# A change to a kernel

A Trainium2 kernel in Tile. Each change is traced through the code before it is run; then its result is given, and at the end why.

## The inputs

From the reference program:

~~~python
D_MODEL = 1024
BATCH = 1
SEQ = 128
DEPTH = 2
DEC_BATCH = 1
DEC_SEQ = 512
PAST_LEN = 128
GRID_W = 64
CHUNK = 64
H_A = 4
DK_A = 128
DV_A = 128
D_A = H_A * DV_A
H_B = 4
DK_B = 128
DV_B = 128
D_B = H_B * DV_B
D_MIX = D_A + D_B
D_FF = 2816
ROPE_BASE = 10000.0
EPS = 1e-6
GATE_FLOOR = 1e-12
IN_SIZES = [H_A * DK_A, H_A * DK_A, H_A * DK_A, D_A, D_A, H_B * DK_B, H_B * DK_B, D_B, D_B]
IN_OFFSETS = [int(v) for v in np.cumsum(IN_SIZES)[:-1]]
D_IN = int(sum(IN_SIZES))
kernel_name = "hybrid_hgrn2_retention_diffusion_step"
_drawn_inputs = setup_inputs
def setup_inputs(seed: int = 0) -> dict:
    key = jax.random.key(seed)
    ks = jax.random.split(key, 20)
    nrm = lambda k, shape, s: jax.random.normal(k, shape, jnp.float32) * s
    base_logit = jnp.log(2.0 ** (5.0 + jnp.arange(H_B, dtype=jnp.float32)) - 1.0)
    return {
        "x_prompt": nrm(ks[0], (BATCH, SEQ, D_MODEL), 1.0),
        "x_sample": nrm(ks[1], (DEC_BATCH, DEC_SEQ, D_MODEL), 1.0),
        "state_hgrn": nrm(ks[2], (DEC_BATCH, DEPTH, 2, H_A, DK_A, DV_A), 0.5),
        "state_ret": nrm(ks[3], (DEC_BATCH, DEPTH, 2, H_B, DK_B, DV_B), 0.5),
        "c": nrm(ks[4], (DEC_BATCH, D_MODEL), 1.0),
        "c_ctx": nrm(ks[5], (D_MODEL,), 1.0),
        "ada_w": nrm(ks[6], (DEPTH, D_MODEL, 6 * D_MODEL), 0.5 * D_MODEL ** -0.5),
        "ada_b": nrm(ks[7], (DEPTH, 6 * D_MODEL), 0.02),
        "norm_mix": 1.0 + nrm(ks[8], (DEPTH, D_MODEL), 0.05),
        "norm_ffn": 1.0 + nrm(ks[9], (DEPTH, D_MODEL), 0.05),
        "w_in": nrm(ks[10], (DEPTH, D_MODEL, D_IN), D_MODEL ** -0.5),
        "hgrn_lb_logits": nrm(ks[11], (DEPTH, 2, H_A * DK_A), 1.0),
        "hgrn_norm": 1.0 + nrm(ks[12], (DEPTH, D_A), 0.05),
        "ret_decay_logit": base_logit[None, None, :] + nrm(ks[13], (DEPTH, 2, H_B), 0.1),
        "ret_norm": 1.0 + nrm(ks[14], (DEPTH, D_B), 0.05),
        "w_out": nrm(ks[15], (DEPTH, D_MIX, D_MODEL), D_MIX ** -0.5),
        "w_up": nrm(ks[16], (DEPTH, D_MODEL, 2 * D_FF), D_MODEL ** -0.5),
        "w_down": nrm(ks[17], (DEPTH, D_FF, D_MODEL), D_FF ** -0.5),
        "norm_final": 1.0 + nrm(ks[18], (D_MODEL,), 0.05),
    }
def setup_inputs(seed=0):
    import zlib
    import numpy as np
    out = dict(_drawn_inputs(seed))
    spreads = {}
    factors = {'state_hgrn': 8.0, 'hgrn_norm': 5.598, 'ret_norm': 5.716, 'norm_ffn': 3.683}
    for name, (base, spread) in spreads.items():
        noise = np.random.default_rng([zlib.crc32(name.encode()), seed]).standard_normal(out[name].shape)
        drawn = base * np.exp(spread * noise) if base else spread * noise
        out[name] = __import__('jax').numpy.asarray(drawn.astype(out[name].dtype))
    for name, factor in factors.items():
        out[name] = (out[name] * factor).astype(out[name].dtype)
    return out
~~~

## The kernel

This version passes the check below. Parts that the changes do not touch are left out, as marked.

~~~python
import math
from contextlib import ExitStack, contextmanager
import numpy as np
import concourse.bass as bass
import concourse.tile as tile
from concourse import mybir
from concourse._compat import with_exitstack
F32 = mybir.dt.float32
F32R = mybir.dt.float32r
I32 = mybir.dt.int32
AF = mybir.ActivationFunctionType
ALU = mybir.AluOpType
AX = mybir.AxisListType
P = 128
DM = 1024
KT = DM // P
NT = 5
TOK = NT * P
HALF = TOK // 2
# ... lines 20 to 26 left out
OFF = {n: i * 512 for i, n in enumerate(["qa", "zf", "zb", "ia", "ga", "qb", "kb", "vb", "gb"])}
RAW_BUFS = 3
W_BUFS = 4
B_BUFS = 13
CH = (11, 11)
LATE = "r2"
LIM = (1, 1)
ORDER = ["h0", "a0", "h1", "b0", "r0", "h2", "r1", "a1", "b1", "r2", "h3", "r3"]
# ... lines 35 to 40 stand in the diff
PR_SPLIT = 0
PR_ADA = 0
PR_SCAN = 0
PE_SCAN = 0
PE_ADA = 0
# ... lines 46 to 53 left out
ADP_BUFS = 2
def view(t, off, dims):
    return bass.AP(t.tensor, t.offset + off, [list(t.ap[0])] + [list(d) for d in dims])
class Stream:
    def __init__(self, net, slots):
# ... lines 59 to 93 stand in the diff
            self.pump()
class PE:
    def __init__(self, net):
        self.net, self.off = net, 0
    def matmul(self, *a, **k):
        with self.net.prio(self.off):
            self.net.nc.tensor.matmul(*a, **k)
    def transpose(self, *a, **k):
        with self.net.prio(self.off):
            self.net.nc.tensor.transpose(*a, **k)
class Net:
    def __init__(self, ctx, tc, a, o):
        self.tc, self.nc, self.a, self.o = tc, tc.nc, a, o
        pool = lambda n, b, **k: ctx.enter_context(tc.tile_pool(name=n, bufs=b, **k))
        self.const = pool("const", 1)
        self.hTp = pool("hTp", 1)
        self.Bp = pool("Bp", B_BUFS)
        self.onp = pool("onp", 4)
        self.rawp = pool("rawp", RAW_BUFS)
        self.whp = pool("whp", W_BUFS)
        self.wlp = pool("wlp", W_BUFS)
        self.adp = pool("adp", ADP_BUFS)
# ... lines 116 to 121 left out
        self.acc = {}
# ... lines 123 to 126 left out
    def prio(self, off):
        if off == 0:
            yield
        else:
            p = self.tc.cur_priority
            self.tc.cur_priority = p - off
            yield
            self.tc.cur_priority = p + (self.tc.cur_priority - (p - off))
    def B(self, name, dt=F32):
        return self.Bp.tile([P, 1280], dt, tag="B", name=name)
    def ON(self, name, dt=F32):
        return self.onp.tile([P, 1280], dt, tag="on", name=name)
    def ps(self, name):
        return self.psp.tile([P, 1024], F32, tag="ps", name=name)
    def sm(self, name, n):
        return self.smp.tile([P, n], F32, tag="sm%d" % n, name=name)
# ... lines 143 to 170 left out
    def setup(self):
        nc, a = self.nc, self.a
        C = self.const
        self.x = C.tile([P, NT, DM], F32, name="x")
        self.ident = C.tile([P, P], F32, name="ident")
        self.onesr = C.tile([P, P], F32R, name="onesr")
        self.mask = C.tile([P, 5, P], I32, name="mask")
        self.rope = C.tile([P, 2, 512], F32, name="rope")
        self.ncol = C.tile([P, 8], F32, name="ncol")
        self.Dm = C.tile([P, DEPTH, NH, P], F32, name="Dm")
        self.cols = C.tile([P, 64], F32, name="cols")
        self.adab = C.tile([P, 96], F32, name="adab")
        self.lbc = C.tile([P, 2, 8], F32, name="lbc")
        self.oml = C.tile([P, 2, 8], F32, name="oml")
        self.gt = C.tile([P, 5, 16], F32, name="gt")
        self.hp = C.tile([P, 16], F32, name="hp")
# ... lines 187 to 219 stand in the diff
        nc.tensor.transpose(pt[:, :64], R1[:64, :P], self.ident[:64, :64])
        nc.tensor.transpose(pt[:, 128:224], R1[:96, P:2 * P], self.ident[:96, :96])
        nc.vector.tensor_copy(self.cols, pt[:, :64])
        nc.vector.tensor_copy(self.adab, pt[:, 128:224])
    def setup_lb(self):
        nc = self.nc
        V = nc.vector
        L0, L1 = self.cols[:, 48:56], self.cols[:, 56:64]
        m = self.sm("m", 8)
        V.tensor_tensor(m, L0, L1, op=ALU.max)
        d = self.sm("d", 16)
        V.tensor_tensor(d[:, :8], L0, m, op=ALU.subtract)
# ... lines 232 to 237 stand in the diff
        p = self.sm("p", 16)
        V.tensor_tensor(p[:, :8], e[:, :8], s, op=ALU.mult)
        V.tensor_tensor(p[:, 8:], e[:, 8:], s, op=ALU.mult)
        V.tensor_tensor(p[:, 8:], p[:, 8:], p[:, :8], op=ALU.add)
        for l in range(2):
            V.tensor_tensor(self.lbc[:, l], p[:, 8 * l:8 * l + 8], p[:, :8], op=ALU.subtract)
            V.tensor_scalar(self.lbc[:, l], self.lbc[:, l], 0.0, 1.0, op0=ALU.max, op1=ALU.min)
            V.tensor_scalar(self.oml[:, l], self.lbc[:, l], -1.0, 1.0, op0=ALU.mult, op1=ALU.add)
# ... lines 246 to 263 stand in the diff
        nc.gpsimd.tensor_tensor(u, self.ep, na, op=ALU.pow)
        yield
        z = self.sm("z", 16)
        V.tensor_scalar(z, u, 2.0, None, op0=ALU.add)
        V.reciprocal(z, z)
        V.tensor_tensor(z, z, u, op=ALU.mult)
        lg = self.const.tile([P, 16], F32, name="lg")
        w = self.const.tile([P, 3, 16], F32, name="w")
        V.tensor_tensor(w[:, 0], z, z, op=ALU.mult)
        K = 9
        V.tensor_scalar(w[:, 1], w[:, 0], 1.0 / (2 * K + 1), 1.0 / (2 * K - 1), op0=ALU.mult, op1=ALU.add)
        for k in range(K - 1, 0, -1):
            V.tensor_tensor(w[:, 1], w[:, 1], w[:, 0], op=ALU.mult)
            V.tensor_scalar(w[:, 1], w[:, 1], 1.0 / (2 * k - 1), None, op0=ALU.add)
        V.tensor_tensor(w[:, 1], w[:, 1], z, op=ALU.mult)
        V.tensor_scalar(w[:, 2], nx, 0.0, None, op0=ALU.max)
        V.scalar_tensor_tensor(w[:, 1], w[:, 1], 2.0, w[:, 2], op0=ALU.mult, op1=ALU.add)
        V.tensor_scalar(lg, w[:, 1], -1.0, None, op0=ALU.mult)
        for n in range(5):
            V.tensor_scalar(self.gt[:, n], lg, self.ncol[:, n:n + 1], None, op0=ALU.mult)
        yield
        t = self.ON("dmt")
        nc.scalar.activation(self.gt, self.gt, AF.Exp)
        for l in range(DEPTH):
            for h in range(NH):
                cf, cb = l * 8 + h, l * 8 + 4 + h
                u = t[:, 512 * (h % 2):512 * (h % 2) + 512]
                nc.scalar.activation(u[:, 0:128], dtri[:, 0:128], AF.Exp, scale=lg[:, cf:cf + 1])
                nc.scalar.activation(u[:, 128:256], dtri[:, 128:256], AF.Exp, scale=lg[:, cb:cb + 1])
# ... lines 293 to 298 stand in the diff
            a["x_sample"].rearrange("b (n p) d -> (b n) p d", p=P)[t - 1]
        self.nc.sync.dma_start(out=self.x[:, t], in_=src)
    def mod_fin(self, l, m, kts):
        V = self.nc.vector
        base = 48 * l + 24 * m
        k0, k1 = kts
        for c in range(2):
            G, S = self.modc[:, l, m, 0, c, k0:k1], self.modc[:, l, m, 1, c, k0:k1]
            V.tensor_tensor(S, S, self.adab[:, base + k0:base + k1], op=ALU.add)
            V.tensor_tensor(G, G, self.adab[:, base + 8 + k0:base + 8 + k1], op=ALU.add)
            ng = self.cols[:, 16 * m + 8 * l + k0:16 * m + 8 * l + k1]
# ... lines 310 to 382 stand in the diff
        for k in range(KT):
            w = self.adp.tile([P, 512], F32, tag="ad", name="adw")
            nc.sync.dma_start(out=w, in_=a["ada_w"][l, k * P:(k + 1) * P, col:col + 512])
            for c in range(2):
# ... lines 387 to 393 stand in the diff
        yield from sink(acc)
    def ada_cols(self, l, m, alloc):
        nc = self.nc
        for which in (1, 0):
            for hf in range(2):
                def sink(acc):
                    yield
                    pc = self.ps("pc")
                    for j in range(8):
                        self.pe.transpose(pc[:, j * P:(j + 1) * P], acc[:, j * P:(j + 1) * P], self.ident)
                    nc.vector.tensor_reduce(self.modc[:, l, m, 1 - which, :, hf * 4:hf * 4 + 4],
                                            pc.rearrange("p (c k n) -> p c k n", c=2, k=4), axis=AX.X, op=ALU.add)
                    yield
                yield from self.ada_chunk(l, 3072 * m + which * 1024 + hf * 512, alloc, sink)
        self.mod_fin(l, m, (0, 8))
    def ada_gate(self, l, m, alloc, out):
        nc, a = self.nc, self.a
        col0 = 3072 * m + 2048
        for c in range(2):
            g = alloc("gate")
            src = a["ada_b"][l, col0:col0 + 1024]
            nc.sync.dma_start(out=g[:, :1024], in_=bass.AP(src.tensor, src.offset, [[0, P], [1, 1024]]))
            out.append(g)
        for hf in range(2):
# ... lines 418 to 431 left out
    def sq(self, t, c0, n, slot, junk):
        self.nc.scalar.activation(junk[:, :n], self.x[:, t, c0:c0 + n], AF.Square,
                                  accum_out=self.ssq[:, t, slot:slot + 1])
    def rstd(self, t, parts):
        nc = self.nc
        ss = self.ssq[:, t, 0:1]
        if parts > 1:
            tot = self.sm("tot", 1)
            nc.vector.tensor_reduce(tot, self.ssq[:, t, 0:parts], axis=AX.X, op=ALU.add)
            ss = tot
        ms = self.sm("ms", 1)
        nc.vector.tensor_scalar(ms, ss, 1.0 / DM, EPS, op0=ALU.mult, op1=ALU.add)
        rs = self.sm("rs", 1)
        nc.gpsimd.tensor_tensor(rs, ms, self.hp[:, :1], op=ALU.pow)
        return rs
    def norm_a(self, t, alloc, parts=1):
        nc = self.nc
        xn = alloc("xn")
        if parts == 1:
            self.sq(t, 0, DM, 0, xn)
        rs = self.rstd(t, parts)
        nc.vector.tensor_scalar(xn[:, :DM], self.x[:, t], rs, None, op0=ALU.mult)
        return xn
    def norm_b(self, t, xn):
        pt = self.ps("pt")
        for k in range(KT):
            self.nc.tensor.transpose(pt[:, k * P:(k + 1) * P], xn[:, k * P:(k + 1) * P], self.ident)
        return pt
    def norm_c(self, t, src, l, m, ks=(0, KT)):
        nc = self.nc
        k0, k1 = ks
        km = (k0 + k1) // 2 if k1 - k0 < 8 else KM[m]
        c = 0 if t == 0 else 1
        full = self.ON("full")
        fv = full[:, :DM].rearrange("p (k n) -> p k n", k=KT)
        sv = src[:, :DM].rearrange("p (k n) -> p k n", k=KT)
        G, S = self.modc[:, l, m, 0, c], self.modc[:, l, m, 1, c]
        hi, lo = self.hT[:, 0, :, t * P:(t + 1) * P], self.hT[:, 1, :, t * P:(t + 1) * P]
        for k in range(k0, km):
            nc.scalar.activation(fv[:, k], sv[:, k], AF.Identity, bias=S[:, k:k + 1], scale=G[:, k:k + 1])
        bc = lambda v: v[:, km:k1].unsqueeze(2).to_broadcast([P, k1 - km, P])
        nc.vector.tensor_tensor(fv[:, km:k1], sv[:, km:k1], bc(G), op=ALU.mult)
        nc.vector.tensor_tensor(fv[:, km:k1], fv[:, km:k1], bc(S), op=ALU.add)
        nc.scalar.copy(hi[:, k0:k1], fv[:, k0:k1])
# ... lines 476 to 487 stand in the diff
            o = pss[u][:, 512 - cut + sl.start:512 - cut + sl.stop]
            for k in range(k0, k1):
                h_hi, h_lo = self.hT[:, 0, k, sl], self.hT[:, 1, k, sl]
# ... lines 491 to 505 stand in the diff
            if mid is not None and i == PUMPI:
                self.W.pump()
            if hf == 1 and k1 == KT:
                self.W.done()
                evacs[u](pss[u][:, 512 - cut:512 - cut + TOK].rearrange("p (a b) -> p a b", a=2))
            yield 5.1e-3 * (TOK - cut if hf else cut)
    def as_(self, ksrc, nslots, groups, evac, pump=True):
        slots = self.W.take(nslots)
        ks = [(s, j) for s, (hi, lo) in enumerate(slots) for j in range(hi.shape[1])]
        mm = self.nc.tensor.matmul
        nk = len(ks)
        for g in groups:
            ps = self.ps("ga")
            for gi, t in enumerate(g):
                o = ps[:, 256 * gi:256 * gi + 256]
                for i, (s, j) in enumerate(ks):
                    hi, lo = slots[s]
                    a_hi, a_lo = ksrc(i, t)
                    mm(o, a_hi, hi[:, j], start=i == 0, stop=False)
                    mm(o, a_hi, lo[:, j], start=False, stop=False)
                    mm(o, a_lo, hi[:, j], start=False, stop=i == nk - 1)
# ... lines 527 to 544 left out
    def hgrn_gemm(self, l, h, first, mid, lim):
        nc = self.nc
        st = {}
        F = st["F"] = self.B("F").rearrange("p (d t) -> p d t", d=2)
        KK = st["KK"] = self.B("KK").rearrange("p (d t) -> p d t", d=2)
        def gate(di, fd, kd):
            lb = self.lbc[:, l, 4 * di + h:4 * di + h + 1]
            om = self.oml[:, l, 4 * di + h:4 * di + h + 1]
            def evac(ps):
                v3 = lambda x: x.rearrange("p (a b) -> p a b", a=2)
                nc.scalar.activation(v3(F[:, fd]), ps, AF.Sigmoid)
                nc.scalar.activation(v3(KK[:, kd]), ps, AF.Sigmoid, scale=-1.0)
                nc.scalar.activation(F[:, fd], F[:, fd], AF.Identity, bias=lb, scale=om)
                nc.scalar.mul(KK[:, kd], KK[:, kd], om)
            return evac
        if not first:
            yield from self.ws(gate(0, 1, 0))
            yield from self.ws(gate(1, 0, 1))
            while len(self.chains) > lim:
                self.step("scan")
        QS = st["QS"] = self.B("QS").rearrange("p (d t) -> p d t", d=2)
        def evq(ps):
            q = QS[:, 0].rearrange("p (a b) -> p a b", a=2)
# ... lines 568 to 574 stand in the diff
    def hgrn_chain(self, l, h, st, vref, on):
        nc = self.nc
        V = nc.vector
        F, KK, QS = st["F"], st["KK"], st["QS"]
        V.tensor_scalar(F, F, FLOOR, None, op0=ALU.max)
        V.tensor_tensor(QS[:, 1], KK[:, 0], KK[:, 1], op=ALU.add)
        QQ = self.B("QQ").rearrange("p (d t) -> p d t", d=2)
        V.tensor_tensor(QQ, F, QS[:, 0:1].to_broadcast([P, 2, TOK]), op=ALU.mult)
        yield
        A = self.B("A")
        A5 = A[:, :TOK].rearrange("p (i t) -> p i t", i=NT)
        def lview(b):
            return [[2 * b, TOK // (2 * b)], [TOK + b, 2], [1, b]]
        def xcopy(b):
            X = self.B("X")
            xd = [[2 * b, TOK // (2 * b)], [b, 2], [1, b]]
            nc.scalar.copy(view(X, 0, xd), view(QQ, 0, lview(b)))
            nc.scalar.copy(view(X, TOK, xd), view(KK, 0, lview(b)))
            return X
        pd = self.ps("pd")
        for i in range(NT):
# ... lines 596 to 600 left out
        for lev in range(7):
# ... lines 602 to 613 left out
            V.tensor_tensor(fa, fa, view(F, b, [[TOK, 2], [2 * b, tb]]), op=ALU.mult)
            p5 = pl[:, :TOK].rearrange("p (i t) -> p i t", i=NT)
            if b < 32:
                V.copy_predicated(A5, self.mask[:, lev:lev + 1].to_broadcast([P, NT, P]), p5)
            else:
                for s0 in range(0, P, b):
                    t0 = s0 ^ b
                    nc.scalar.copy(A5[s0:s0 + b, :, t0:t0 + b], p5[s0:s0 + b, :, t0:t0 + b])
            yield
        T128 = self.smp.tile([P, 2, NT], F32, tag="t128", name="T128")
        V.tensor_copy(T128, view(F, 0, [[TOK, 2], [P, NT]]))
        S = self.B("S")
        S8 = S[:, :1024].rearrange("p (d j n) -> p d j n", d=2, j=4)
        nc.sync.dma_start(out=S8[:, :, 0], in_=self.a["state_hgrn"][0, l, :, h].rearrange("d k v -> k d v"))
        pk = self.ps("pk")
        order = [(0, 0), (0, 1), (0, 2), (0, 3), (1, 0), (1, 4), (1, 3), (1, 2)]
        for j, (d, i) in enumerate(order):
            self.pe.transpose(pk[:, j * P:(j + 1) * P], KK[:, d, i * P:(i + 1) * P], self.ident)
# ... lines 632 to 637 stand in the diff
            self.pe.matmul(pu[:, j * P:(j + 1) * P], kT[:, j * P:(j + 1) * P], v5[:, i, hc:hc + P],
                             start=True, stop=True)
# ... lines 640 to 645 stand in the diff
            self.pe.matmul(o, A5[:, i], v5[:, i, hc:hc + P], start=True, stop=i == 0)
            if i:
                self.pe.matmul(o, QQ[:, 1, i * P:(i + 1) * P], S8[:, 0, i - 1], start=False, stop=False)
                self.pe.matmul(o, QQ[:, 0, i * P:(i + 1) * P], S8[:, 1, 4 - i], start=False, stop=True)
        yield
        self.head_out(po[:, :TOK], A[:, TOK:], on, hc)
    def states(self, S, S8, pu, oname, l, h, dec):
        nc = self.nc
        for j in range(3):
            for d in range(2):
                i = (j + 1) if d == 0 else (4 - j)
                nc.vector.scalar_tensor_tensor(S8[:, d, j + 1], S8[:, d, j], dec(d, i),
                                               pu[:, (4 * d + j + 1) * P:(4 * d + j + 2) * P],
                                               op0=ALU.mult, op1=ALU.add)
        so = S[:, 1024:1280].rearrange("p (d n) -> p d n", d=2)
        nc.scalar.copy(so, pu.rearrange("p (d j n) -> p d j n", d=2, j=4)[:, :, 0])
        nc.scalar.dma_start(out=self.o[oname][0, l, :, h].rearrange("d k v -> k d v"), in_=so)
    def head_out(self, src, junk, on, hc):
        nc = self.nc
        ss = self.sm("hs", 16)
        for i in range(NT):
# ... lines 667 to 672 left out
    def ret_gemm(self, l, h):
        nc = self.nc
        QR = self.B("QR").rearrange("p (d t) -> p d t", d=2)
        for d in range(2):
            def evac(ps, d=d):
                o = QR[:, d].rearrange("p (a b) -> p a b", a=2)
                if d == 0:
                    nc.scalar.copy(o, ps)
                else:
                    nc.scalar.mul(o, ps, float(np.float32(P ** -0.5)))
            yield from self.ws(evac)
        return QR
    def ret_chain(self, l, h, QR, vref, on):
        nc = self.nc
        V = nc.vector
        SW = self.B("SW")
        sw = SW[:, :1024].rearrange("p (d t) -> p d t", d=2)
        for q in range(4):
            s = q ^ 1
            nc.scalar.copy(sw[32 * q:32 * q + 32], QR[32 * s:32 * s + 32, :, P:])
        Cb = self.rope[:, 0:1].to_broadcast([P, 2, 512])
        Sb = self.rope[:, 1:2].to_broadcast([P, 2, 512])
        qs = QR[:, :, P:]
        V.tensor_tensor(qs, qs, Cb, op=ALU.mult)
# ... lines 697 to 702 stand in the diff
        for i in range(NT):
            self.pe.matmul(pa[:, i * P:(i + 1) * P], QR[:, 1, i * P:(i + 1) * P], QR[:, 0, i * P:(i + 1) * P],
                             start=True, stop=True)
        V.tensor_tensor(A5, pa[:, :TOK].rearrange("p (i t) -> p i t", i=NT),
                        self.Dm[:, l, h:h + 1].to_broadcast([P, NT, P]), op=ALU.mult)
        S = self.B("Sr")
        S8 = S[:, :1024].rearrange("p (d j n) -> p d j n", d=2, j=4)
        nc.sync.dma_start(out=S8[:, :, 0], in_=self.a["state_ret"][0, l, :, h].rearrange("d k v -> k d v"))
        pk = self.ps("pkr")
        for i in range(NT):
            self.pe.transpose(pk[:, i * P:(i + 1) * P], QR[:, 1, i * P:(i + 1) * P], self.ident)
        kT = self.B("kTr")
# ... lines 715 to 721 left out
        for j, (o, i) in enumerate([(0, 0), (0, 1), (0, 2), (0, 3), (4, 0), (4, 4), (4, 3), (4, 2)]):
# ... lines 723 to 746 left out
    def mixer(self, l, mid):
        self.on = []
        self.g_m = []
        vr, on = {}, {}
        for i, op in enumerate(ORDER):
# ... lines 752 to 756 left out
            nm = "ab"[k == "r"] + str(j // 2)
# ... lines 758 to 773 left out
        self.on = [on[n] for n in ("a0", "a1", "b0", "b1")]
# ... lines 775 to 778 left out
    def g_unit(self, l, u):
        nc = self.nc
        on = self.on[u]
        ot = []
        def tpose(ts):
# ... lines 784 to 786 left out
            pt = self.ps("pto")
# ... lines 788 to 792 left out
            for c in range(2):
# ... lines 794 to 797 left out
                src = pt[:, c * n * P:(c + 1) * n * P]
# ... lines 799 to 803 left out
            sg = self.adp.tile([P, 512], F32, tag="ad", name="sg")
# ... lines 805 to 813 left out
    def x_add(self, gates, n0, t, ps, slot):
        nc = self.nc
        g = gates[0 if t == 0 else 1][:, n0:n0 + 256]
        tmp = self.adp.tile([P, 512], F32, tag="ad", name="xa")
        nc.vector.tensor_tensor(tmp[:, :256], ps, g, op=ALU.mult)
        xs = self.x[:, t, n0:n0 + 256]
        nc.vector.tensor_tensor(xs, xs, tmp[:, :256], op=ALU.add)
        if slot is not None:
            self.sq(t, n0, 256, slot, tmp[:, 256:])
    def w_out(self, l):
        self.finish("ada", (l, "gm"))
        def src(i, t):
            return self.oT[i][:, 0, t * P:(t + 1) * P], self.oT[i][:, 1, t * P:(t + 1) * P]
        for n in range(2):
# ... lines 828 to 830 left out
                self.x_add(self.g_m, 256 * n, t, ps[:, :256], n)
            yield from self.as_(src, 2, [[t] for t in range(NT)], evac)
        if l == 0:
            self.finish("ada", (0, "cf"))
# ... lines 835 to 843 stand in the diff
        mm = self.nc.tensor.matmul
        for n, t in order:
            ps = self.ps("ga")
            o = ps[:, :256]
            for i in range(KT):
                hi, lo = slots[2 * (n - 2) + i // 4]
                j = i % 4
                a_hi, a_lo = ksrc(i, t)
                mm(o, a_hi, hi[:, j], start=i == 0, stop=False)
                mm(o, a_hi, lo[:, j], start=False, stop=False)
                mm(o, a_lo, hi[:, j], start=False, stop=i == KT - 1)
                if i == 3:
                    yield 1.31
            if t == NT - 1:
                self.W.done(2, n == 2 or not HOLD)
            evac(n, t, ps)
            yield 1.31
    def flush_norm(self, l, m):
        while self.pend:
            t, xn = self.pend.pop(0)
            self.norm_c(t, self.norm_b(t, xn), l, m)
    def ffn(self, l, mid):
# ... lines 866 to 871 left out
        for ci, nch in enumerate(CH):
# ... lines 873 to 895 left out
            def src(i, t):
# ... lines 897 to 899 left out
            for n in range(4):
                fin = last and n == 3
                if fin and l + 1 < DEPTH:
                    self.drain("ada")
# ... lines 904 to 915 left out
    def final(self, t):
        nc = self.nc
        if t == 0:
            self.nf = self.ON("nf")
            src = self.a["norm_final"]
            nc.sync.dma_start(out=self.nf[:, :DM], in_=bass.AP(src.tensor, 0, [[0, P], [1, DM]]))
        y = self.B("y")
        rs = self.rstd(t, 4)
        nc.vector.scalar_tensor_tensor(y[:, :DM], self.x[:, t], rs, self.nf[:, :DM], op0=ALU.mult, op1=ALU.mult)
        if t == 0:
            dst = self.o["o_prompt"].rearrange("b t d -> (b t) d")
        else:
            dst = self.o["o_sample"].rearrange("b (n p) d -> (b n) p d", p=P)[t - 1]
        nc.sync.dma_start(out=dst, in_=y[:, :DM])
    def slots(self):
        a = self.a
        out = []
        def ws(w, c):
            out.append((w[:, c:c + P].rearrange("(k p) n -> p k n", p=P), KT, P))
        def as_(w, r0, nk, c):
            for k in range(0, nk, 4):
                kk = min(4, nk - k)
                r = r0 + k * P
                out.append((w[r:r + kk * P, c:c + 256].rearrange("(k p) n -> p k n", p=P), kk, 256))
        for l in range(DEPTH):
            wi, wo, wu, wd = a["w_in"][l], a["w_out"][l], a["w_up"][l], a["w_down"][l]
            for op in ORDER:
                k, j = op[0], int(op[1])
                if k in "ab":
                    as_(wi, 0, KT, OFF["ia" if k == "a" else "vb"] + 256 * j)
                for nm in {"h": ("zf", "zb", "qa"), "r": ("qb", "kb")}.get(k, ()):
                    ws(wi, OFF[nm] + P * j)
            for u in GO:
                as_(wi, 0, KT, OFF["gb" if u // 2 else "ga"] + 256 * (u % 2))
            for n in range(4):
                as_(wo, 0, KT, 256 * n)
            f0 = 0
            for nch in CH:
                for f in range(f0, f0 + nch):
                    ws(wu, f * P)
                    ws(wu, DFF + f * P)
                for n in range(4):
                    as_(wd, f0 * P, nch, 256 * n)
                f0 += nch
        return out
# ... lines 961 to 970 stand in the diff
            self.run(self.w_out(l), {"ada": Q_ADA[1]})
            self.run(self.ffn(l, lambda n=l: self.flush_norm(n, 1)), {"ada": Q_ADA[2]})
            mid = lambda n=l + 1: self.flush_norm(n, 0)
@with_exitstack
def tile_backbone(ctx: ExitStack, tc: tile.TileContext, a, o):
    Net(ctx, tc, a, o).build()
_INS = ["x_prompt", "x_sample", "state_hgrn", "state_ret", "c", "c_ctx", "ada_w", "ada_b", "norm_mix", "norm_ffn",
        "w_in", "hgrn_lb_logits", "hgrn_norm", "ret_decay_logit", "ret_norm", "w_out", "w_up", "w_down", "norm_final"]
_OUTS = [("o_prompt", (1, 128, 1024)), ("o_sample", (1, 512, 1024)),
         ("o_hgrn", (1, 2, 2, 4, 128, 128)), ("o_ret", (1, 2, 2, 4, 128, 128))]
def _consts():
    f = np.float32
    i = np.arange(P)
    mask = np.zeros((P, 5, P), np.int32)
    for lev in range(5):
        b = 1 << lev
        same = (i[:, None] // (2 * b)) == (i[None, :] // (2 * b))
        opp = ((i[:, None] // b) % 2) != ((i[None, :] // b) % 2)
        mask[:, lev] = same & opp
# ... lines 990 to 992 left out
    rope = np.zeros((P, 2, 512), f)
# ... lines 994 to 999 left out
    dtri = np.stack([np.maximum(d, 0), np.maximum(-d, 0), (d >= 0).astype(f), (d <= 0).astype(f)], 1)
    ncol = np.zeros((P, 8), f)
# ... lines 1002 to 1018 left out
~~~

## The check

Each version is built for the chip and then run in the instruction-level simulator with its race detector on. The run must end, and the outputs must be finite and agree with the reference within bounds. A version can fail by a data race, a semaphore race, a deadlock, NaN or inf, wrong values, a read of memory that it has not written, or a refusal by the build. The simulator fills memory that was never written with NaN and refuses most reads of bytes that still belong to an earlier tile. Tile gives a tile its slot at its first write; tiles of one tag take their slots in the order in which the code first writes them, while other ready work may be reordered; a deadlock over slots is found when the kernel is built. The race detector takes semaphore waits and drains, with what follows from them, as order. Queue order serves between TensorE's matmuls and transposes, except in the row-tile case below; on another engine it does not order a compute instruction's write after an earlier compute instruction's read, whatever the distance. It also counts as data races, when nothing orders them, two engines on one PSUM bank and 32-partition quadrant, reads included; two matmuls from different row tiles of one tiling mode into one bank and quadrant; and two Pool instructions in which different Q7 cores both read or both write the same 16 partitions, the cores being counted from each operand's start partition. A wait on an engine's compute instruction covers its earlier compute instructions. Most reads of SBUF or PSUM bytes last written under another tensor's name are refused, padding included.

## Change 1, to the kernel above

~~~diff
--- before.py
+++ after.py
@@ -35,6 +35,14 @@
 RR = 0
 GO = (0, 1, 2, 3)
 MIDI = 2
+ACC0 = -25.0
+XTV = (0, 2, 4)
+KD = 3
+AGE = 1
+YA = 0
+YB = 0
+YC = 0
+YD = 0
 PUMPI = 1
 CUT = 256
 LOP = 0
@@ -59,35 +67,36 @@
         self.net, self.slots = net, slots
         self.loaded = self.split = self.used = 0
         self.raw, self.ready = {}, {}
-    def pump(self, limit=W_BUFS):
+    def load(self):
+        src, kk, nn = self.slots[self.loaded]
+        raw = self.net.rawp.tile([P, 1024], F32, tag="raw", name="raw")
+        self.net.nc.sync.dma_start(out=raw[:, :kk * nn].rearrange("p (k n) -> p k n", k=kk), in_=src)
+        self.raw[self.loaded] = (raw, kk, nn)
+        self.loaded += 1
+    def cut(self):
         net, nc = self.net, self.net.nc
+        raw, kk, nn = self.raw.pop(self.split)
+        n = kk * nn
+        hi = net.whp.tile([P, 1024], F32R, tag="wh", name="wh")
+        lo = net.wlp.tile([P, 1024], F32R, tag="wl", name="wl")
+        nc.scalar.copy(hi[:, :n], raw[:, :n])
+        nc.vector.tensor_tensor(lo[:, :n], raw[:, :n], hi[:, :n].bitcast(F32), op=ALU.subtract)
+        self.ready[self.split] = (hi[:, :n].rearrange("p (k n) -> p k n", k=kk),
+                                  lo[:, :n].rearrange("p (k n) -> p k n", k=kk))
+        self.split += 1
+    def pump(self):
         while True:
-            moved = False
-            if self.split < self.loaded and self.split < self.used + min(limit, W_BUFS):
-                i = self.split
-                raw, kk, nn = self.raw.pop(i)
-                n = kk * nn
-                hi = net.whp.tile([P, 1024], F32R, tag="wh", name="wh")
-                lo = net.wlp.tile([P, 1024], F32R, tag="wl", name="wl")
-                with net.prio(PR_SPLIT):
-                    nc.scalar.copy(hi[:, :n], raw[:, :n])
-                    nc.vector.tensor_tensor(lo[:, :n], raw[:, :n], hi[:, :n].bitcast(F32), op=ALU.subtract)
-                self.ready[i] = (hi[:, :n].rearrange("p (k n) -> p k n", k=kk),
-                                 lo[:, :n].rearrange("p (k n) -> p k n", k=kk))
-                self.split += 1
-                moved = True
-            if self.loaded < len(self.slots) and self.loaded < self.split + min(limit, RAW_BUFS):
-                src, kk, nn = self.slots[self.loaded]
-                raw = net.rawp.tile([P, 1024], F32, tag="raw", name="raw")
-                nc.sync.dma_start(out=raw[:, :kk * nn].rearrange("p (k n) -> p k n", k=kk), in_=src)
-                self.raw[self.loaded] = (raw, kk, nn)
-                self.loaded += 1
-                moved = True
-            if not moved:
+            if self.split < self.loaded and self.split < self.used + W_BUFS:
+                self.cut()
+            elif self.loaded < len(self.slots) and self.loaded < self.split + RAW_BUFS:
+                self.load()
+            else:
                 return
-    def take(self, n=1, off=0):
-        assert self.split >= self.used + off + n, (self.split, self.used, off, n)
-        return [self.ready.pop(self.used + off + j) for j in range(n)]
+    def get(self, i):
+        assert i < self.split, (i, self.split)
+        return self.ready.pop(i)
+    def take(self, n):
+        return [self.get(self.used + j) for j in range(n)]
     def done(self, n=1, pump=True):
         self.used += n
         if pump:
@@ -187,33 +196,29 @@
         self.ep = C.tile([P, 16], F32, name="ep")
         self.ssq = C.tile([P, NT, 4], F32, name="ssq")
         self.modc = C.tile([P, DEPTH, 2, 2, 2, 8], F32, name="modc")
-        nc.sync.dma_start(out=self.ident, in_=a["ident"])
         R0 = self.ON("R0")
         nc.sync.dma_start(out=R0[0:8, :P], in_=a["c_ctx"].rearrange("(k p) -> k p", p=P))
         nc.sync.dma_start(out=R0[8:16, :P], in_=a["c"].rearrange("b (k p) -> (b k) p", p=P))
+        nc.scalar.dma_start(out=self.ident, in_=a["ident"])
+        R1 = self.R1 = self.ON("R1")
+        for r, nm, n, e in ((0, "norm_mix", 16, "l (k p) -> (l k) p"), (16, "norm_ffn", 16, "l (k p) -> (l k) p"),
+                            (32, "hgrn_norm", 8, "l (k p) -> (l k) p"), (40, "ret_norm", 8, "l (k p) -> (l k) p"),
+                            (48, "hgrn_lb_logits", 16, "l d (k p) -> (l d k) p")):
+            nc.scalar.dma_start(out=R1[r:r + n, :P], in_=a[nm].rearrange(e, p=P))
+        nc.scalar.dma_start(out=R1[:96, P:2 * P], in_=a["ada_b"].rearrange("l (k p) -> (l k) p", p=P))
+        self.lgx = C.tile([P, 16], F32, name="lgx")
+        nc.scalar.dma_start(out=self.lgx, in_=bass.AP(a["ret_decay_logit"].tensor, 0, [[0, P], [1, 16]]))
+        nc.scalar.dma_start(out=self.ncol, in_=a["ncol"])
         nc.gpsimd.memset(self.hp, -0.5)
         nc.gpsimd.memset(self.ep, float(np.float32(math.e)))
-        sr = self.B("sr", F32R)
-        srv = sr[:, :1024].rearrange("p (k n) -> p k n", k=KT)
-        nc.gpsimd.memset(sr[:, :1024].bitcast(F32), 0.0)
+        warm = self.sm("warm", 1)
+        nc.scalar.activation(warm, self.hp[:, :1], AF.Silu)
         nc.scalar.activation(R0[0:16, :P], R0[0:16, :P], AF.Silu)
         pt = self.ps("pt")
         nc.tensor.transpose(pt[:, :16], R0[:16, :P], self.ident[:16, :16])
         self.sTt = C.tile([P, 16], F32, name="sTt")
         nc.vector.tensor_copy(self.sTt, pt[:, :16])
         self.sT = self.sTt.rearrange("p (c k) -> p c k", c=2)
-        skc = self.sTt.rearrange("p (c k) -> p k c", c=2)
-        nc.vector.tensor_copy(srv[:, :, 0:2], skc)
-        nc.vector.tensor_tensor(srv[:, :, 2:4], skc, srv[:, :, 0:2].bitcast(F32), op=ALU.subtract)
-        self.srv = srv
-        R1 = self.ON("R1")
-        for r, nm, n, e in ((0, "norm_mix", 16, "l (k p) -> (l k) p"), (16, "norm_ffn", 16, "l (k p) -> (l k) p"),
-                            (32, "hgrn_norm", 8, "l (k p) -> (l k) p"), (40, "ret_norm", 8, "l (k p) -> (l k) p"),
-                            (48, "hgrn_lb_logits", 16, "l d (k p) -> (l d k) p")):
-            nc.scalar.dma_start(out=R1[r:r + n, :P], in_=a[nm].rearrange(e, p=P))
-        nc.scalar.dma_start(out=R1[:96, P:2 * P], in_=a["ada_b"].rearrange("l (k p) -> (l k) p", p=P))
-        nc.scalar.dma_start(out=self.mask, in_=a["mask"].rearrange("p (b s) -> p b s", b=5))
-        self.R1 = R1
     def setup_cols(self):
         nc, R1 = self.nc, self.R1
         pt = self.ps("pt")
@@ -232,6 +237,9 @@
         V.tensor_tensor(d[:, 8:], L1, m, op=ALU.subtract)
         e = self.sm("e", 16)
         nc.gpsimd.tensor_tensor(e, self.ep, d, op=ALU.pow)
+        return lambda: self.setup_lb2(e)
+    def setup_lb2(self, e):
+        V = self.nc.vector
         s = self.sm("s", 8)
         V.tensor_tensor(s, e[:, :8], e[:, 8:], op=ALU.add)
         V.reciprocal(s, s)
@@ -246,18 +254,14 @@
     def ret_tables(self):
         nc, a = self.nc, self.a
         V = nc.vector
-        lgx = self.sm("lgx", 16)
-        nc.sync.dma_start(out=lgx, in_=bass.AP(a["ret_decay_logit"].tensor, 0, [[0, P], [1, 16]]))
-        nc.sync.dma_start(out=self.ncol, in_=a["ncol"])
-        nc.sync.dma_start(out=self.rope, in_=a["rope"].rearrange("p (b s) -> p b s", b=2))
-        dtri = self.ON("dtri")
-        nc.sync.dma_start(out=dtri[:, :512], in_=a["dtri"])
+        lgx, dtri = self.lgx, self.ON("dtri")
+        nc.scalar.dma_start(out=dtri[:, :512], in_=a["dtri"])
         onef = self.adp.tile([P, 512], F32, tag="ad", name="onef")
         nc.gpsimd.memset(onef[:, :P], 1.0)
-        nc.vector.tensor_copy(self.onesr, onef[:, :P])
+        self.pin(nc.vector.tensor_copy(self.onesr, onef[:, :P]))
         yield
         nx = self.sm("nx", 16)
-        V.tensor_scalar(nx, lgx, -1.0, None, op0=ALU.mult)
+        self.pin(V.tensor_scalar(nx, lgx, -1.0, None, op0=ALU.mult))
         na = self.sm("na", 16)
         V.tensor_tensor(na, lgx, nx, op=ALU.min)
         u = self.sm("u", 16)
@@ -293,6 +297,8 @@
                 V.tensor_tensor(u[:, 256:512], u[:, 0:256], dtri[:, 256:512], op=ALU.mult)
                 V.tensor_tensor(self.Dm[:, l, h], u[:, 256:384], u[:, 384:512], op=ALU.add)
         yield
+    def pin(self, ins):
+        return self.tc.keep_in_program_order(ins)
     def load_x(self, t):
         a = self.a
         src = a["x_prompt"].rearrange("b t d -> (b t) d") if t == 0 else \
@@ -310,73 +316,105 @@
             V.scalar_tensor_tensor(G, G, 1.0, ng, op0=ALU.add, op1=ALU.mult)
     def ada_first(self):
         nc, a = self.nc, self.a
-        raws = []
-        xT = {}
+        V = nc.vector
+        raws, xn, rs, xt = [], {}, {}, {}
         def load(i):
-            hf, which, j = i // 8, 1 - (i // 4) % 2, i % 4
-            col = which * 1024 + hf * 512
-            w = self.B("adw")
-            nc.sync.dma_start(out=w[:, :1024].rearrange("p (k n) -> p k n", k=2),
-                              in_=a["ada_w"][0, 2 * j * P:(2 * j + 2) * P, col:col + 512].rearrange(
-                                  "(k p) n -> p k n", p=P))
-            raws.append(w)
-        for i in range(3):
-            load(i)
-        nxt = 3
-        for i in range(16):
-            hf, which, j = i // 8, 1 - (i // 4) % 2, i % 4
-            if nxt < 16:
-                load(nxt)
-                nxt += 1
-            if i in (1, 3, 5, 7, 9):
-                self.load_x(i // 2)
-            if j == 0:
-                pr = self.ps("pr")
-            w = raws.pop(0)
-            hi, lo = self.B("ahi", F32R), self.B("alo", F32R)
-            nc.scalar.copy(hi[:, :1024], w[:, :1024])
-            nc.vector.tensor_tensor(lo[:, :1024], w[:, :1024], hi[:, :1024].bitcast(F32), op=ALU.subtract)
-            for kk in range(2):
-                k = 2 * j + kk
-                for n, wv in enumerate((hi, lo)):
-                    nc.tensor.matmul(pr[:, :512], self.srv[:, k], wv[:, kk * 512:kk * 512 + 512],
-                                     start=k == 0 and n == 0, stop=k == KT - 1 and n == 1)
-            if j == 3:
-                row = self.B("row")
-                nc.scalar.copy(row[:4, :512], pr[:4, :512])
-                if i == 3:
-                    self.setup_cols()
-                pc = self.ps("pc")
-                for q in range(4):
-                    nc.tensor.transpose(pc[:, 4 * q:4 * q + 4], row[:4, q * P:(q + 1) * P], self.ident[:4, :4])
-                cc = self.sm("cc", 16)
-                nc.vector.tensor_copy(cc, pc[:, :16])
-                c3 = cc.rearrange("p (k c) -> p k c", c=4)
-                nc.vector.tensor_tensor(
-                    self.modc[:, 0, 0, 1 - which, :, hf * 4:hf * 4 + 4].rearrange("p c k -> p k c"),
-                    c3[:, :, 0:2], c3[:, :, 2:4], op=ALU.add)
-                if which == 0:
-                    self.mod_fin(0, 0, (hf * 4, hf * 4 + 4))
-            if i in (5, 7, 9, 11, 13):
-                t = (i - 5) // 2
-                xT[t] = self.norm_a(t, self.ON)
-            if i in (6, 8, 10, 12, 14):
-                t = (i - 6) // 2
-                pt = self.norm_b(t, xT[t])
-                xt = self.B("xt")
-                nc.scalar.copy(xt[:, :DM], pt)
-                xT[t] = xt
-            if i == 8:
-                self.setup_lb()
-            if i == 9:
-                self.new_hT()
-            if i >= 11:
-                self.norm_c(i - 11, xT[i - 11], 0, 0, (0, 4))
-            if i >= 14:
-                self.W.pump(i - 13)
+            col = (1 - i % 2) * 1024 + (i // 2) * 512
+            for j in range(4):
+                w = self.B("adw")
+                nc.sync.dma_start(out=w[:, :1024].rearrange("p (k n) -> p k n", k=2),
+                                  in_=a["ada_w"][0, 2 * j * P:(2 * j + 2) * P, col:col + 512].rearrange(
+                                      "(k p) n -> p k n", p=P))
+                raws.append(w)
+        pr, row = {}, {}
+        def mm(i, j0, j1):
+            if j0 == 0:
+                pr[i] = self.ps("pr")
+            for k in range(2 * j0, 2 * j1):
+                nc.tensor.matmul(pr[i][:2, :512], self.sT[:, :, k], raws[4 * i + k // 2][:, k % 2 * 512:k % 2 * 512 + 512],
+                                 start=k == 0, stop=k == KT - 1)
+            if j1 == 4:
+                row[i] = self.adp.tile([P, 512], F32, tag="ad", name="row")
+                nc.scalar.copy(row[i][:2, :512], pr[i][:2, :512])
+        def fin(i):
+            k0 = i // 2 * 4
+            pc = self.ps("pc")
+            for q in range(4):
+                nc.tensor.transpose(pc[:, 2 * q:2 * q + 2], row[i][:2, q * P:(q + 1) * P], self.ident[:2, :2])
+            dst = self.modc[:, 0, 0, i % 2, :, k0:k0 + 4]
+            bias = self.adab[:, 8 * (1 - i % 2) + k0:8 * (1 - i % 2) + k0 + 4]
+            V.tensor_tensor(dst, pc[:, :8].rearrange("p (k c) -> p c k", c=2),
+                            bias.unsqueeze(1).to_broadcast([P, 2, 4]), op=ALU.add)
+            if i % 2 == 0:
+                V.scalar_tensor_tensor(dst, dst, 1.0, self.cols[:, k0:k0 + 4].unsqueeze(1).to_broadcast([P, 2, 4]),
+                                       op0=ALU.add, op1=ALU.mult)
+        def sq(t):
+            xn[t] = self.ON("xn")
+            self.sq(t, 0, DM, 0, xn[t])
+            rs[t] = self.rstd(t, 1)
+        def tp(t):
+            V.tensor_scalar(xn[t][:, :DM], self.x[:, t], rs[t], None, op0=ALU.mult)
+            pt = self.norm_b(t, xn[t])
+            xt[t] = self.B("xt")
+            (V.tensor_copy if t in XTV else nc.scalar.copy)(xt[t][:, :DM], pt)
+        def ncc(t, hf, kd=KD):
+            k0, c = 4 * hf, 0 if t == 0 else 1
+            f = xt[t][:, :DM].rearrange("p (k n) -> p k n", k=KT)[:, k0:k0 + 4]
+            G, S = (self.modc[:, 0, 0, w, c, k0:k0 + 4] for w in range(2))
+            hi, lo = (self.hT[:, d, k0:k0 + 4, t * P:(t + 1) * P] for d in range(2))
+            for k in range(4):
+                if k >= kd:
+                    nc.scalar.activation(f[:, k], f[:, k], AF.Identity, bias=S[:, k:k + 1], scale=G[:, k:k + 1])
+                else:
+                    V.tensor_scalar(f[:, k], f[:, k], G[:, k:k + 1], S[:, k:k + 1], op0=ALU.mult, op1=ALU.add)
+            nc.scalar.copy(hi, f)
+            V.tensor_tensor(lo, f, hi.bitcast(F32), op=ALU.subtract)
+        load(0)
         for t in range(NT):
-            self.norm_c(t, xT[t], 0, 0, (4, 8))
-        self.W.pump()
+            self.load_x(t)
+        load(1)
+        for _ in range(3):
+            self.W.load()
+        load(2)
+        self.new_hT()
+        mm(0, 0, 2)
+        self.setup_cols()
+        mm(0, 2, 4)
+        lb = self.setup_lb()
+        sq(0)
+        fin(0)
+        sq(1)
+        tp(0)
+        sq(2)
+        tp(1)
+        sq(3)
+        tp(2)
+        lb()
+        mm(1, 0, 1)
+        sq(4)
+        tp(3)
+        mm(1, 1, 3)
+        tp(4)
+        mm(1, 3, 4)
+        load(3)
+        nc.sync.dma_start(out=self.mask, in_=a["mask"].rearrange("p (b s) -> p b s", b=5))
+        nc.sync.dma_start(out=self.rope, in_=a["rope"].rearrange("p (b s) -> p b s", b=2))
+        self.W.cut()
+        fin(1)
+        ncc(0, 0)
+        ncc(1, 0)
+        self.W.cut()
+        ncc(2, 0)
+        ncc(3, 0)
+        ncc(4, 0)
+        self.W.cut()
+        out = [(0, 0, 0, 4), lambda: mm(2, 0, 2), (1, 0, 0, 4), lambda: mm(2, 2, 4),
+               (0, 1, 0, 4), lambda: fin(2), (2, 0, 0, 4), lambda: mm(3, 0, 2), (1, 1, 0, 4),
+               lambda: mm(3, 2, 4), (2, 1, 0, 4), lambda: fin(3)]
+        out += [lambda t=t: ncc(t, 1) for t in range(NT)]
+        out += [(u, hf, 4, 8) for hf in range(2) for u in range(3)]
+        out.append(self.W.pump)
+        return out
     def ada_chunk(self, l, col, alloc, sink):
         nc, a = self.nc, self.a
         acc = alloc("acc")
@@ -387,7 +425,7 @@
                 d = acc[:, 512 * c:512 * c + 512]
                 s = self.sT[:, c, k:k + 1]
                 if k == 0:
-                    nc.vector.tensor_scalar(d, w, s, None, op0=ALU.mult)
+                    self.pin(nc.vector.tensor_scalar(d, w, s, None, op0=ALU.mult))
                 else:
                     nc.vector.scalar_tensor_tensor(d, w, s, d, op0=ALU.mult, op1=ALU.add)
             yield
@@ -476,12 +514,13 @@
         (nc.gpsimd if LOP else nc.vector).tensor_tensor(lo[:, k0:k1], fv[:, k0:k1], hi[:, k0:k1].bitcast(F32), op=ALU.subtract)
     def new_hT(self):
         self.hT = self.hTp.tile([P, 2, KT, TOK], F32R, tag="hT", name="hT")
-    def ws(self, *evacs, mid=None, ksplit=False):
+    def ws(self, *evacs, mid=None, order=None):
         n = len(evacs)
         slots = [None] * n
         pss = [None] * n
-        cut = HALF if mid is None else CUT
+        cut = HALF if mid is None and order is None else CUT
         mm = self.nc.tensor.matmul
+        base = self.W.used
         def part(u, hf, k0, k1):
             hi, lo = slots[u]
             sl = slice(cut, TOK) if hf else slice(0, cut)
@@ -491,15 +530,16 @@
                 mm(o, hi[:, k], h_hi, start=k == 0, stop=False)
                 mm(o, hi[:, k], h_lo, start=False, stop=False)
                 mm(o, lo[:, k], h_hi, start=False, stop=k == KT - 1)
-        if ksplit:
-            order = [(u, hf, 0, 4) for u in range(n) for hf in range(2)] + \
-                [(u, hf, 4, 8) for u in range(n) for hf in range(2)]
-        else:
+        if order is None:
             order = [(u, hf, 4 * q, 4 * q + 4) for hf in range(2) for u in range(n) for q in range(2)]
-        for i, (u, hf, k0, k1) in enumerate(order):
+        for i, op in enumerate(order):
+            if callable(op):
+                op()
+                continue
+            u, hf, k0, k1 = op
             if pss[u] is None:
                 pss[u] = self.ps("gw")
-                slots[u], = self.W.take(off=u)
+                slots[u] = self.W.get(base + u)
             part(u, hf, k0, k1)
             if mid is not None and i == MIDI:
                 mid()
@@ -568,7 +608,9 @@
             nc.scalar.activation(q, ps, AF.Sigmoid)
             nc.vector.tensor_tensor(q, q, ps, op=ALU.mult)
         if first:
-            yield from self.ws(gate(0, 1, 0), gate(1, 0, 1), evq, mid=mid, ksplit=mid is None)
+            yield from self.ws(gate(0, 1, 0), gate(1, 0, 1), evq, mid=mid, order=self.boot_order)
+            self.boot_order = None
+            self.boot.close()
         else:
             yield from self.ws(evq)
         return st
@@ -632,6 +674,8 @@
         kT = self.B("kT")
         nc.scalar.copy(kT[:, :1024], pk)
         yield
+        if YB:
+            yield
         v5, hc = vref[0], (h % 2) * P
         pu = self.ps("pu")
         for j, (d, i) in enumerate(order):
@@ -640,6 +684,8 @@
         self.states(S, S8, pu, "o_hgrn", l, h,
                     lambda d, i: T128[:, 1 - d, i:i + 1])
         yield
+        if YC:
+            yield
         po = self.ps("po")
         for i in range(NT):
             o = po[:, i * P:(i + 1) * P]
@@ -697,6 +743,8 @@
         V.tensor_tensor(sw, sw, Sb, op=ALU.mult)
         V.tensor_tensor(qs, qs, sw, op=ALU.add)
         yield
+        if YA:
+            yield
         A = self.B("Ar")
         A5 = A[:, :TOK].rearrange("p (i t) -> p i t", i=NT)
         pa = self.ps("pa")
@@ -835,9 +883,13 @@
         self.new_hT()
         def evac2(n, t, ps):
             self.x_add(self.g_m, 256 * n, t, ps[:, :256], n)
-            self.flush_norm(l, 1)
+            age[0] += 1
+            if age[0] >= AGE or n == 3 and t > 2:
+                self.flush_norm(l, 1)
             if n == 3:
                 self.pend.append((t, self.norm_a(t, self.ON, 4)))
+                age[0] = 0
+        age = [0]
         yield from self.as2(src, OUT_ORDER, evac2)
     def as2(self, ksrc, order, evac):
         slots = self.W.take(4)
@@ -961,10 +1013,13 @@
     def build(self):
         nc = self.nc
         self.W = Stream(self, self.slots())
+        self.boot = ExitStack()
+        self.boot.enter_context(self.tc.manual_schedule())
         self.setup()
-        self.ada_first()
+        self.boot_order = self.ada_first()
         self.lanes.append(("tables", self.ret_tables()))
         self.lanes.append(((0, "cf"), self.ada_cols(0, 1, self.ON)))
+        self.acc["ada"] = ACC0
         mid = None
         for l in range(DEPTH):
             self.run(self.mixer(l, mid), {"scan": Q_SCAN, "ada": Q_ADA[0]})
~~~

### Trace

1. The hunks in order.
- Constants: ACC0, XTV, KD, AGE, and YA to YD all 0.
- Stream: `pump` splits into `load` and `cut`; `get(i)` is added. Tags raw (3 slots), wh and wl (4 each).
- setup: ident, R1, lgx and ncol go on the ACT queue; `sr`/`srv` go; `warm` is added; mask moves later.
- setup_lb is cut in two around the Pool `pow`.
- ret_tables: lgx is a const tile, and two instructions are pinned.
- ada_first is rewritten with fp32 matmuls, and returns an order list.
- ada_chunk: one pin.
- ws: takes `order`, slots by `base + u`, cut 256 when an order is given.
- hgrn_gemm: boot order, then `self.boot.close()`.
- Chains: yields under zero constants.
- w_out: `age`. build: manual schedule, ACC0.

2. Stream indices. `self.W.load()` runs three times: loaded=3, raw slots 3 of 3. Three `cut()` calls pop raw 0, 1, 2: split=3. In ws `base`=0, so `get(0..2)` meets `assert i < self.split` with 3. After (0,1,4,8), `done()` makes used=1 and pumps. Load 3, cut 3 (3<5), load 4, cut 4 (4<5), then loads 5, 6, 7 until 8<5+3 fails. Cut 3 takes the fourth wh slot. Cut 4 needs slot 0's, whose last matmul is in the `part` call just before. With used=2 and 3 the same holds for slots 1 and 2. The indices agree. For later ws calls, all first touches came before any `done`, so `base + u` equals the old `used + off`.

3. Tag B, 13 slots, in order of first write. load(0), load(1), load(2): 12. xt[0]: 13. xt[1] needs a free one; `mm(0, 2, 4)` has already read the last tile of load(0), so four free up. xt[1..4] take them: load(1) 4 + load(2) 4 + xt 5 = 13. load(3) follows `mm(1, 3, 4)`, so load(1)'s four are free: 13 again. F and KK are only named before ws; their first writes come in `evacs[u]` after every `ncc(t, 1)`, `mm(2..)` and `mm(3..)`. Does any allocation wait for a reader placed later? None in this count.

4. Tag on, 4 slots: R0, R1, xn[0] at sq(0), xn[1] at sq(1). sq(2) needs one: R0's last reader is the setup transpose, R1's is setup_cols, both earlier. sq(3) comes after tp(1), sq(4) after tp(2). At most three xn are live (at sq(2), in written order, only 1 and 2 are). The tables' dtri comes after tp(4). It fits.

5. Tag sm1: rs[0] is kept past sq(1), so rs[0], ms and rs[1] are live together: three slots. The pool's count is in left-out lines. Does the passing code bound it? In ret_tables nx is read at `w[:, 2]`, while `pow` reads na and writes u: three sm16 tiles live. One pool serves all `sm` tags, so bufs is at least 3. sq(2) comes after tp(0), which frees rs[0]: three again. sm16 `e` crosses to `lb()` with no other sm16 taken between.

6. Tag ad, 2 slots. row[2] is written in `mm(2, 2, 4)` and read in `fin(2)` after (0,1,0,4), which yields. If a lane then writes onef or adw, each is consumed before its next yield, so one row plus one other fits.

7. PSUM tiles are two banks each, so at most four. In the boot order: pss0, pr2, pss1; pr2 is copied out; pc of fin(2); pss2; pr3; pr3 is copied to row; pc of fin(3) beside pss0, 1 and 2. Maximum four, each reuse after its reader. Open groups: with cut 256, hf 0 writes columns 256 to 511 and hf 1 writes 512 to 895. These are separate 2 KiB banks, so no `start` clears another open group's bits, which the Trainium skill's PSUM page warns of. The evacuation reads 256 to 895, exactly 640 columns.

8. hT reads. (0,0,0,4) reads k 0..3, tokens 0..255: ncc(0,0) and ncc(1,0). (0,1,0,4) reads tokens 256..639: ncc(2..4, 0). Every (u,hf,4,8) follows the five `ncc(t, 1)`, and these follow fin(2) and fin(3). All 12 parts appear once; `start` is k==0 and `stop` k==7. Evacuations come at hf 1 for u=0, 1, 2.

9. Modulation arithmetic. load(i) takes column (1 - i%2)*1024 + (i//2)*512: i=0 is the scale, first half, and `modc[..., i % 2, ...]` index 0 is G. The bias is adab[8+k0] for G and adab[k0] for S, as in mod_fin with base 0. The norm gain is cols[k0:k0+4]. `raws[4 * i + k // 2]` with i=3, k=7 is raws[15], half 1. pc column 2q+c regroups as "(k c) -> p c k". The result is (1+G)*ng, matching.

10. Operands: the matmul is fp32 by fp32, stationary [128,2], moving 512, one bank at partitions 0 and 1. `bias` is SBUF and pc is the only PSUM tensor input. hi and lo are written as F32R by ACT and Vector. `self.ident[:2, :2]` matches two row partitions. Pool touches SBUF only.

11. New names and moved reads. lgx and ncol are loaded in setup. rope and mask are loaded before ws starts. cols and adab are written by setup_cols before fin(0). lbc and oml are written in `lb()` before the gates. `m` and `d` are not read in setup_lb2. srv has no printed reader left. `warm` reads hp after its memset and is read by nobody.

12. Space: const with lgx 34,496; hT 40,960; B 66,560; on 20,480; raw 12,288; wh and wl 32,768; ad 4,096; total 211,648 of about 212,800, leaving about 1,200 for small tiles at 192 per buffer (up to 6). Growth is 64 bytes. The small pool's count is left out; an overflow would need the old version within 64 bytes of full.

13. Ordering. `self.boot` opens before setup and closes after the first ws. Program order has every release before its reuse (steps 2 to 7), so holding that order makes no cycle. The pinned instructions come after their producers in the code. ACC0 = -25 delays lanes; do gt, Dm and onesr still precede their readers? The lane runner and the mixer's `finish` calls are left out. Printed `finish` calls exist for (l,"gm") and (0,"cf"), and `cf` queues behind the tables. For r0 this stays open.

14. w_out: age goes to at least 1 before the test, so with AGE=1 flush_norm runs on every call as before. `age` is bound before evac2 is called. `boot_order` is None at layer 1, so `mid` gives cut 256 there.

15. Weighing: no printed line yields a fault. The riskiest new access is load(3) into a full B pool, closed by `mm(1, 3, 4)` standing before it; next is rs held across sq, closed by the three-live bound. Remaining risk lies in the hidden lane guard, the space margin and the schedule calls. The forecast is a pass.

Verdict before the run: it passes the check (chance of passing: 77 in 100).

### Result

The version passed the check.

## Why change 1 passed

A near version deadlocked:

~~~text
DeadlockException: Deadlock detected!
Tile raw_554 (needed by I-555, InstDMACopy from kernel.py::73) is waiting for a slot of tag 'raw' (without tag= or offset=, a tile's tag is its name) of pool 'rawp' (bufs=3); all of that tag's slots are held by raw_147, raw_149, raw_151.
Tile xt_240 (needed by I-241, InstTensorCopy from kernel.py::361) is waiting for a slot of tag 'B' of pool 'Bp' (bufs=13); all of that tag's slots are held by adw_139, adw_141, adw_143, adw_145, adw_153, adw_155, adw_157, adw_159, adw_161, adw_163, adw_165, adw_167, xt_222.
If the tiles on a line above must be live at the same time, raise bufs= for their tag or give some of them another tag.
[cut]
~~~

From that version to this one:

~~~diff
--- before.py
+++ after.py
@@ -257,6 +257,4 @@
         lgx, dtri = self.lgx, self.ON("dtri")
         nc.scalar.dma_start(out=dtri[:, :512], in_=a["dtri"])
-        nc.scalar.dma_start(out=self.mask, in_=a["mask"].rearrange("p (b s) -> p b s", b=5))
-        nc.scalar.dma_start(out=self.rope, in_=a["rope"].rearrange("p (b s) -> p b s", b=2))
         onef = self.adp.tile([P, 512], F32, tag="ad", name="onef")
         nc.gpsimd.memset(onef[:, :P], 1.0)
@@ -379,5 +377,4 @@
             self.W.load()
         load(2)
-        load(3)
         self.new_hT()
         mm(0, 0, 2)
@@ -400,4 +397,7 @@
         tp(4)
         mm(1, 3, 4)
+        load(3)
+        nc.sync.dma_start(out=self.mask, in_=a["mask"].rearrange("p (b s) -> p b s", b=5))
+        nc.sync.dma_start(out=self.rope, in_=a["rope"].rearrange("p (b s) -> p b s", b=2))
         self.W.cut()
         fin(1)
~~~

The narrowest place is tag `B`, 13 slots, while `self.tc.manual_schedule()` is open. `load(0)`, `load(1)` and `load(2)` write 12 `adw` tiles and `tp(0)` writes `xt[0]`, the 13th. `mm(0, 2, 4)` has already read the last tile of `load(0)`, so four slots return for `xt[1]` to `xt[4]`. In written order the four tiles of `load(1)` are free after `mm(1, 3, 4)`, and only there does `load(3)` take slots: 4 of `load(2)`, 5 `xt` and 4 new make 13.

The near version called `load(3)` right after `load(2)`. Its four tiles took the 13th slot and three of those freed by `load(0)`, leaving one, for `xt[0]`. The message lists 12 `adw` tiles and `xt_222`; by the count these are loads 1, 2 and 3 and `xt[0]`, and `xt_240` is `xt[1]`. The `raw` line is likely a consequence: the three raw tiles wait for `self.W.cut()`, which stands later still.

The deciding rule is slot reuse in first-write order, from the checker's stated rules and the message. That the manual schedule holds program order is likely, from its name and this result. Moving `mask` and `rope` frees no `B` slot.

On a chip. No chip run of this version is shown, and a pass in the simulator leaves that open.

The trace in hindsight. The forecast was right. Step 3 decided it: it walked tag `B` in write order and placed `load(3)` after `mm(1, 3, 4)`. Step 4 is loose in "At most three xn are live" when counted in written order: there `tp(0)` precedes `sq(2)`, `tp(1)` precedes `sq(3)` and `tp(2)` precedes `sq(4)`, so in that order at most two are. Its conclusion that four slots suffice stands. Step 12's sums recount correctly with 32-byte padding, but the small pool's count is left out; the pass settles that it fits. Step 13 left the guard for r0 open and took the manual schedule to hold program order; the pass settles the guard for this build in the checker, while what order the schedule holds stays likely.

To carry over. When a prefetch is moved in a section scheduled by hand, count its tag's slots in first-write order, and check that each tile whose slot is reused has its last reader before the new tile's first write.
